# A change to a kernel

A Trainium2 kernel in Tile for eight cores. Each change is traced through the code before it is run; then its result is given, and at the end why.

## The inputs

From the reference program:

~~~python
D_MODEL = 1024
BATCH = 1
SEQ = 2048
DEPTH = 1
GRID_W = 64
HEAD_DIM = 64
ATTN_WIDTH = D_MODEL // 2
N_HEADS = ATTN_WIDTH // HEAD_DIM
N_KV_HEADS = max(1, N_HEADS // 4)
KV_WIDTH = N_KV_HEADS * HEAD_DIM
CONV_CH = D_MODEL - ATTN_WIDTH
CONV_GROUPS = 8
CONV_GROUP_DIM = CONV_CH // CONV_GROUPS
MIX_WIDTH = ATTN_WIDTH + CONV_CH
IN_COLS = ATTN_WIDTH + 2 * KV_WIDTH + 2 * CONV_CH
CONV_WIDTH = 31
FFN_CONV_WIDTH = 3
D_FF = (11 * D_MODEL // 4 + 127) // 128 * 128
ROPE_THETA = 10000.0
ROPE_FREQS = HEAD_DIM // 4
Q_BLOCK = 128
EPS = 1e-6
ALPHA = (2.0 * DEPTH) ** 0.25
BETA = (8.0 * DEPTH) ** -0.25
kernel_name = "hybrid_attn_conformer_convffn_deepnorm_adaln"
_first_inputs = setup_float32
_narrow_inputs = setup_float32
~~~

The reference program's inputs, by name, type and shape, before any split over the cores:

~~~text
x: bfloat16 [1, 2048, 1024]
c: bfloat16 [1, 1024]
w_ada: bfloat16 [1, 1024, 6144]
b_ada: bfloat16 [1, 6144]
w_in: bfloat16 [1, 1024, 1792]
q_norm_g: bfloat16 [1, 64]
k_norm_g: bfloat16 [1, 64]
conv_dw_w: bfloat16 [1, 31, 512]
conv_dw_b: bfloat16 [1, 512]
conv_ln_g: bfloat16 [1, 512]
conv_ln_b: bfloat16 [1, 512]
w_conv_pw2: bfloat16 [1, 512, 512]
attn_out_g: bfloat16 [1, 8, 64]
conv_out_g: bfloat16 [1, 8, 64]
w_o: bfloat16 [1, 1024, 1024]
ln1_g: bfloat16 [1, 1024]
ln1_b: bfloat16 [1, 1024]
w_up: bfloat16 [1, 1024, 5632]
ffn_dw_w: bfloat16 [1, 3, 5632]
ffn_dw_b: bfloat16 [1, 5632]
w_down: bfloat16 [1, 2816, 1024]
ln2_g: bfloat16 [1, 1024]
ln2_b: bfloat16 [1, 1024]
~~~

## The kernel

This version passes the check below. Parts that the changes do not touch are left out, as marked.

~~~python
from contextlib import ExitStack
import numpy as np
import concourse.bass as bass
import concourse.tile as tile
from concourse import libnrt, mybir
f32 = mybir.dt.float32
f32r = mybir.dt.float32r
bf = mybir.dt.bfloat16
AF = mybir.ActivationFunctionType
ALU = mybir.AluOpType
AX = mybir.AxisListType
PSUM = bass.MemoryType.PSUM
# ... lines 13 to 18 left out
def _tables():
    s = 2048
    inv = (10000.0 ** (-np.arange(16, dtype=np.float32) / np.float32(16))).astype(np.float32)
    t = np.arange(s)
    ar = (t // 64).astype(np.float32)[:, None] * inv
    ac = (t % 64).astype(np.float32)[:, None] * inv
    ang = np.concatenate([ar, ar, ac, ac], 1)
    ang = np.concatenate([ang, ang], 1).T
    cs = np.stack([np.cos(ang), np.sin(ang)], 1).astype(np.float32)
    rt = np.zeros((128, 128), np.float32)
    for b in range(0, 128, 32):
        for d in range(16):
            rt[b + 16 + d, b + d] = -1.0
            rt[b + d, b + 16 + d] = 1.0
    bo = np.zeros((128, 128), np.float32)
    bo[:64, :64] = 1 / 64
    bo[64:, 64:] = 1 / 64
    mk = np.ones((8, 128, 2), np.float32)
    mk[0, :, 0] = 0
    mk[7, :, 1] = 0
    id32 = np.tile(np.eye(32, dtype=np.float32), (4, 1))
    neg = np.zeros((128, 2), np.float32)
    neg[64, 0] = neg[0, 1] = -1.0
    consts = np.concatenate([np.eye(128, dtype=np.float32), rt, bo, id32, neg], 1)
    return np.ascontiguousarray(cs), np.ascontiguousarray(consts), mk
def weave(main, side, lo=0, hi=None):
    n = len(main) if hi is None else hi
    done = 0
    for i, step in enumerate(main):
        step()
        want = len(side) if i >= n - 1 else max(0, (i + 1 - lo)) * len(side) // max(1, n - lo)
        while done < want:
            side[done]()
            done += 1
    for k in range(done, len(side)):
        side[k]()
def kernel(tc, ins, outs):
    nc = tc.nc
    out = outs[0]
    PE, DVE, ACT, POOL, SP = nc.tensor, nc.vector, nc.scalar, nc.gpsimd, nc.sync
    pid = nc.partition_id()
    cs_np, const_np, mk_np = _tables()
    cs_d = nc.inline_tensor(cs_np)
    const_d = nc.inline_tensor(const_np)
    mk_d = nc.inline_tensor(mk_np)
    x = ins["x"][0]
    w_in = ins["w_in"][0].rearrange("(k p) n -> p k n", p=128)
    es = ExitStack()
    pool = lambda name, **kw: es.enter_context(tc.tile_pool(name=name, **kw))
    P = pool("pers", bufs=1)
    WU = pool("wup", bufs=3)
    W = pool("work", bufs=2)
    DR = es.enter_context(tc.tile_pool(name="dram", bufs=1, space=bass.MemoryType.DRAM))
    PS = ExitStack()
    ps = PS.enter_context(tc.tile_pool(name="ps1", bufs=1, space=PSUM))
    T = lambda shape, dt, name: P.tile(shape, dt, name=name)
    ring = {"b": ["s0", "s1", "s2"], "m": ["m0", "m1", "m2"], "x": ["x0"], "f": ["m0", "m1", "m2", "x0"], "pv": ["pv"]}
    def pt_(kind, name, shape, dt=f32):
        tag = ring[kind].pop(0)
        ring[kind].append(tag)
        return ps.tile(list(shape), dt, name=name, tag=tag, bufs=1)
    def pb(name, shape=(128, 512), dt=f32):
        return pt_("b", name, shape, dt)
    def px(name, shape=(128, 512), dt=f32):
        return pt_("x", name, shape, dt)
    MAN = ExitStack()
    MAN.enter_context(tc.manual_schedule(engines={mybir.EngineType.PE, mybir.EngineType.DVE, mybir.EngineType.Activation,
                                                  mybir.EngineType.Pool, mybir.EngineType.SP}))
    E1 = ExitStack()
    e1 = E1.enter_context(tc.tile_pool(name="e1", bufs=1, side="right"))
    E0 = ExitStack()
    e0 = E0.enter_context(tc.tile_pool(name="e0", bufs=1, side="right"))
    AT = ExitStack()
    at = AT.enter_context(tc.tile_pool(name="at", bufs=1))
    A_ = lambda shape, dt, name: at.tile(shape, dt, name=name)
    cc_t = T([128, 1], bf, "c_sb")
    SP.dma_start(out=cc_t[:], in_=ins["c"].rearrange("o p -> p o"))
    xo = T([128, 2, 1024], bf, "xo")
    wada = e0.tile([128, 2048], bf, name="wada")
    for t in range(2):
        SP.dma_start(out=xo[:, t, :], in_=x[bass.ds(pid * 256 + t * 128, 128), :])
    SP.dma_start(out=wada[:], in_=ins["w_ada"][0][:, 0:2048])
# ... lines 101 to 120 stand in the diff
    onet = T([128, 1], f32, "onet")
    DVE.memset(onet[:], 1.0)
    nhalf = T([128, 8], f32, "nhalf")
    POOL.memset(nhalf[:], -0.5)
    EG = T([128, 10, 16], bf, "EG")
    POOL.memset(EG[:], 0.0)
    ones512b = T([128, 128], bf, "ones512b")
    DVE.memset(ones512b[:], 1 / 512)
    vown = A_([128, 2, 2, 65], bf, "vown")
    DVE.memset(vown[:, :, :, 64:65], 1.0)
    mpad = A_([128, 2, 4, 65], f32r, "mpad")
    DVE.memset(mpad[:].bitcast(f32), 0.0)
    mB = A_([128, 2, 4], f32r, "mB")
    se = T([128, 1], f32, "se")
    DVE.tensor_scalar(se[:], cc_t[:], -43.0, None, op0=ALU.max)
    ACT.activation(se[:], se[:], AF.Exp, scale=-1.0)
    DVE.tensor_scalar(se[:], se[:], 1.0, None, op0=ALU.add)
    sr = T([128, 1], f32, "sr")
    DVE.reciprocal(sr[:], se[:])
    sc = T([128, 1], f32, "sc")
    DVE.tensor_tensor(sc[:], cc_t[:], sr[:], op=ALU.mult)
    shl = T([128, 2], bf, "shl")
    DVE.tensor_copy(shl[:, 0:1], sc[:])
    DVE.tensor_tensor(shl[:, 1:2], sc[:], shl[:, 0:1], op=ALU.subtract)
    KA = A_([128, 8, 256], f32r, "KA")
    KB = A_([128, 8, 256], f32r, "KB")
    qa = A_([128, 4, 256], f32r, "qa")
# ... lines 148 to 156 stand in the diff
        ve = W.tile([128, 1], f32, name="ve", bufs=3)
        rs = W.tile([128, 1], f32, name="rs", bufs=3)
        DVE.tensor_scalar(ve[0:rows, :], mv[0:rows, 1:2], EPS, None, op0=ALU.add)
        POOL.tensor_tensor(rs[0:rows, :], ve[0:rows, :], nhalf[0:rows, 0:1], op=ALU.pow)
        return mv, rs
    def stats_b(mv, rs, rows=128):
        nb = W.tile([128, 1], f32, name="nb", bufs=3)
        DVE.scalar_tensor_tensor(nb[0:rows, :], mv[0:rows, 0:1], -1.0, rs[0:rows, :], op0=ALU.mult, op1=ALU.mult)
        return nb
    def bn(st, src, h, rows=128):
        DVE.bn_stats(st[0:rows, h, :], src[:, h * 512:h * 512 + 512])
    new_st = lambda: W.tile([128, 2, 6], f32, name="st6", bufs=3)
    mod = T([128, 48], f32, "mod")
    mod1 = T([128, 16], f32, "mod1")
    vec = T([128, nrow1], f32, "vec")
    identb = T([128, 128], bf, "identb")
    def mod_mm(lo, hi, wsrc):
        n = hi - lo
        pm = (pb if lo == 0 else px)("pmod")
        for m in range(n):
            PE.matmul(pm[:, 2 * m:2 * m + 2], lhsT=wsrc[:, m * 128:m * 128 + 128], rhs=shl[:], start=True, stop=True)
        part = T([128, n], f32, f"part{lo}")
        DVE.tensor_reduce(part[:], pm[:, 0:2 * n].rearrange("p (m t) -> p m t", t=2), axis=AX.X, op=ALU.add)
        return part
    def mod_gather(lo, hi, part):
        allp = T([128, 8, hi - lo], f32, f"allp{lo}")
        with tc.collective(replica_groups=G8, shared_outs=[allp[:]], sems=1) as cc:
            cc.remote_dma_broadcast_einops(allp[:], part[:], remote_sem=cc.sems[0], repeat="R p f -> S p R f")
            cc.wait_inc(cc.sems[0], 16, acquire=[allp[:]])
        return allp
    def mod_sum(lo, hi, allp):
        DVE.tensor_reduce(mod[:, lo:hi], allp[:].rearrange("p r m -> p m r"), axis=AX.X, op=ALU.add)
        DVE.tensor_tensor(mod[:, lo:hi], mod[:, lo:hi], vec[:, lo:hi], op=ALU.add)
    xn = e0.tile([128, 2, 1024], f32r, name="xn")
    st0, st1 = new_st(), new_st()
    bn(st0, xo[:, 0, :], 0)
    bn(st0, xo[:, 0, :], 1)
    m0 = stats_a(st0)
    bn(st1, xo[:, 1, :], 0)
    nb0 = stats_b(*m0)
    ACT.activation(xn[:, 0, :], xo[:, 0, :], AF.Identity, bias=nb0[:], scale=m0[1][:])
    bn(st1, xo[:, 1, :], 1)
    m1_ = stats_a(st1)
# ... lines 200 to 246 stand in the diff
    u16 = e1.tile([128, 8, 288], bf, name="u16")
    pqk = pb("pq")
    for i, d in enumerate((0, 4, 1, 5, 2, 6, 3, 7)):
        pt = ptm[d // 2][:, d % 2, :]
        if d < 4:
            ACT.activation(u32[:, d, :], pt, AF.Identity, bias=mod[:, d:d + 1], scale=mod1[:, d:d + 1])
        else:
            DVE.tensor_scalar(u32[:, d, :], pt, mod1[:, d:d + 1], mod[:, d:d + 1], op0=ALU.mult, op1=ALU.add)
        PE.matmul(pqk[:, 0:256], lhsT=wqk[:, d, 512:640], rhs=u32[:, d, :], start=i == 0, stop=i == 7)
# ... lines 256 to 261 stand in the diff
        ACT.activation(sq[:, 0:n], pq[:, 0:n], AF.Square)
        og = off[gname]
        if n == 256:
            DVE.tensor_scalar(qg[:, 0:n], pq[:, 0:n], vec[:, og:og + 1], None, op0=ALU.mult)
# ... lines 266 to 276 stand in the diff
        if last:
            ACT.preload_act_table_set("exp_and_others")
        nt = n // 256
        v3 = lambda ap: ap[:, 0:n].rearrange("p (j t) -> p j t", t=256)
        cosb = cs[:, 0:1, :].to_broadcast([128, nt, 256])
        sinb = cs[:, 1:2, :].to_broadcast([128, nt, 256])
        t1 = qw.tile([128, 512], f32, name="t1", bufs=1)
        t2 = qw.tile([128, 512], f32, name="t2", bufs=1)
        (DVE if n == 256 else POOL).tensor_tensor(v3(t1), v3(qg[:].bitcast(f32)), cosb, op=ALU.mult)
# ... lines 286 to 329 stand in the diff
        DVE.tensor_copy(vown[:, :, :, 0:64], pvv[:])
# ... lines 331 to 339 stand in the diff
        if ch < 3:
            POOL.tensor_copy(wt[:, 0, :, 0:1], VA[:, 0, 0, 0, 0:1].unsqueeze(1).to_broadcast([128, 2, 1]))
        for vg in range(2):
            SP.dma_start(out=wt[:, :, vg, :], in_=wup[:, :, vg * 2816 + ch * 256:vg * 2816 + ch * 256 + 256])
        return wt
    wadb = wqb[:].rearrange("p k n -> p (k n)")
# ... lines 346 to 379 stand in the diff
        js = slice(jp * 2, jp * 2 + 2)
        m4 = W.tile([128, 2, 2, 4], f32, name="m4")
        def step(ji, ch):
            j = jp * 2 + ji
            mxs = [pt_("m", "mx", [128, 512]) for _ in range(2)]
            PE.matmul(mxs[0][:], lhsT=qa[0:64, j, qs],
                      rhs=KA[0:64, ch * 2:ch * 2 + 2, :].rearrange("p r t -> p (r t)"), start=True, stop=True)
            PE.matmul(mxs[1][:], lhsT=qb[64:128, j, qs],
                      rhs=KB[64:128, ch * 2:ch * 2 + 2, :].rearrange("p r t -> p (r t)"), start=True, stop=True)
            for kv in range(2):
                DVE.tensor_reduce(m4[:, ji, kv, ch:ch + 1], mxs[kv][:], axis=AX.X, op=ALU.max)
            if ji == 1 and ch == 3:
                DVE.tensor_reduce(mpad[:, qt, js, 64], m4[:, :, 0, :], axis=AX.X, op=ALU.max)
                DVE.tensor_reduce(mB[:, qt, js], m4[:, :, 1, :], axis=AX.X, op=ALU.max)
        def rows():
            pmx = px("pmx", (128, 4, 128))
            for ji in range(2):
                PE.matmul(pmx[0:65, ji, :], lhsT=mpad[:, qt, jp * 2 + ji, :], rhs=ident, start=True, stop=True)
            for ji in range(2):
                PE.matmul(pmx[0:1, 2 + ji, :], lhsT=mB[:, qt, jp * 2 + ji:jp * 2 + ji + 1], rhs=ident, start=True, stop=True)
# ... lines 400 to 438 stand in the diff
    e2 = E2.enter_context(tc.tile_pool(name="e2", bufs=1, side="right"))
    E3 = ExitStack()
    e3 = E3.enter_context(tc.tile_pool(name="e3", bufs=1, side="right"))
    wpw = e3.tile([128, 4, 512], bf, name="wpw")
    for c in range(2):
        for r in range(2):
            SP.dma_start(out=wpw[64 * c:64 * c + 64, 2 * r:2 * r + 2, :],
                         in_=ins["w_conv_pw2"][0].rearrange("(u c r i) n -> c r i u n", u=2, c=2, r=2)[c, r])
    wo = e2.tile([128, 8, 1024], bf, name="wo")
    wo_d = ins["w_o"][0]
    SP.dma_start(out=wo[:, 4:8, :], in_=wo_d[512:1024, :].rearrange("(k p) n -> p k n", p=128))
    for kv in range(2):
        SP.dma_start(out=wo[kv * 64:kv * 64 + 64, 0:4, :],
                     in_=wo_d[kv * 256:kv * 256 + 256, :].rearrange("(j d) n -> d j n", d=64))
    hc = e3.tile([128, 4, 256], bf, name="hc")
    pc = []
    def conv_begin():
        ring["m"] = ["m0", "m1", "m2"]
        ring["m"].pop()
        pc.append(px("pc0", (128, 2, 256)))
        pc.append(ps.tile([128, 2, 256], f32, name="pc1", tag="m2", bufs=1))
    def conv_end():
        for r in range(2):
            for u in range(2):
                q = 2 * r + u
                o_ = off["conv_dw_b"] + q
                if r:
                    DVE.tensor_scalar(hc[:, q, :], pc[r][:, u, :], vec[:, o_:o_ + 1], None, op0=ALU.add)
                else:
                    ACT.activation(hc[:, q, :], pc[r][:, u, :], AF.Identity, bias=vec[:, o_:o_ + 1])
        ring["m"] = ["m0", "m1", "m2"]
    def taps(u, lo, hi):
        for t in range(lo, hi):
            for c in range(2):
                for r in range(2):
                    PE.matmul(pc[r][64 * c:64 * c + 64, u, :], lhsT=dgw[64 * r:64 * r + 64, 2 * u + c, t, :],
                              rhs=hT[64 * r:64 * r + 64, 2 * u + c, 1 + t:257 + t], start=t == 0, stop=t == 30,
                              tile_position=(64 * r, 64 * c))
    cuts = [0, 4, 8, 12, 16, 20, 24, 28, 31]
    conv = [conv_begin] + [lambda u=u, i=i: taps(u, cuts[i], cuts[i + 1]) for u in range(2) for i in range(8)]
    def gates():
        mod_sum(16, 48, allp1)
        DVE.tensor_scalar(mod1[:, 8:16], mod[:, 32:40], 1.0, None, op0=ALU.add)
        gcol = T([128, 2, 8], f32r, "gcol")
        DVE.tensor_copy(gcol[:, 0, :], mod[:, 16:24])
        DVE.tensor_copy(gcol[:, 1, :], mod[:, 40:48])
        pgt = px("pgt", (16, 128))
        PE.transpose(pgt[:].bitcast(f32r), gcol[:].rearrange("p a b -> p (a b)"), ident)
        grow = T([16, 128], bf, "grow")
        ACT.copy(grow[:], pgt[:])
        gdram = DR.tile([16, 128], bf, name="gdram")
        SP.dma_start(out=gdram[:], in_=grow[:])
        SP.dma_start(out=gate[:].rearrange("p a b -> p (a b)"),
                     in_=gdram[:].rearrange("a b -> (a b)").partition_broadcast(128))
    gate = T([128, 2, 1024], bf, "gate")
    gb = e2.tile([128, 4, 1024], bf, name="gb")
    rows2 = e3.tile([88, 2, 128], bf, name="rows2")
    wd0 = e2.tile([128, 11, 1024], bf, name="wd0")
    wdd = ins["w_down"][0].rearrange("(k p) n -> p k n", p=128)
    def late_loads():
        for i, n in enumerate(("ln1_g", "ln1_b", "ln2_g", "ln2_b")):
            SP.dma_start(out=gb[:, i, :], in_=ins[n][0].partition_broadcast(128))
        SP.dma_start(out=rows2[0:44, 0, :], in_=ins["ffn_dw_b"][0].rearrange("(r p) -> r p", p=128))
        for i, (a, b) in enumerate([(44, 0), (0, 1), (44, 1)]):
            SP.dma_start(out=rows2[a:a + 44, b, :], in_=ins["ffn_dw_w"][0, i, :].rearrange("(r p) -> r p", p=128))
        SP.dma_start(out=wd0[:], in_=wdd[:, 0:11, :])
    def wo_scale(k, h):
        hs_ = slice(h * 512, h * 512 + 512)
        POOL.tensor_tensor(wo[:, k, hs_], wo[:, k, hs_], gate[:, 0, hs_], op=ALU.mult)
    cen = e3.tile([128, 4, 256], bf, name="cen")
    csq = e3.tile([128, 4, 256], bf, name="csq")
    hs = e3.tile([128, 4, 256], bf, name="hs")
    V = {}
    def c_mean():
        V["mu"] = px("pmu")
        for g in range(4):
            PE.matmul(V["mu"][:, 0:256], lhsT=ones512b[:], rhs=hc[:, g, :], start=g == 0, stop=g == 3)
    def c_cen(g):
        DVE.tensor_tensor(cen[:, g, :], hc[:, g, :], V["mu"][:, 0:256], op=ALU.subtract)
        ACT.activation(csq[:, g, :], cen[:, g, :], AF.Square)
    def c_var():
        pva = px("pva", (128, 2))
        for t in range(2):
            for g in range(4):
                PE.matmul(pva[:, t:t + 1], lhsT=csq[:, g, t * 128:t * 128 + 128], rhs=ones512b[:, 0:1], start=g == 0, stop=g == 3)
        va = e3.tile([128, 2], f32, name="va")
        DVE.tensor_scalar(va[:], pva[:], EPS, None, op0=ALU.add)
        V["vr"] = e3.tile([128, 2], f32, name="vr")
        POOL.tensor_tensor(V["vr"][:], va[:], nhalf[:, 0:2], op=ALU.pow)
    def c_bc():
        V["rs"] = prs = px("prs", (128, 256))
        for t in range(2):
            dg = e3.tile([128, 128], bf, name="dgt", bufs=2)
            DVE.tensor_scalar(dg[:], identb[:], V["vr"][:, t:t + 1], None, op0=ALU.mult)
            PE.matmul(prs[:, t * 128:t * 128 + 128], lhsT=onesb[:], rhs=dg[:], start=True, stop=True)
        V["rsb"] = e3.tile([128, 256], bf, name="rsb")
        ACT.copy(V["rsb"][:], prs[:])
    def c_norm(g):
        cn = e3.tile([128, 256], bf, name="cn", bufs=2)
        POOL.tensor_tensor(cn[:], cen[:, g, :], V["rsb"][:], op=ALU.mult)
        hn = e3.tile([128, 256], bf, name="hn", bufs=2)
        og, ob = off["conv_ln_g"] + g, off["conv_ln_b"] + g
        DVE.tensor_scalar(hn[:], cn[:], vec[:, og:og + 1], vec[:, ob:ob + 1], op0=ALU.mult, op1=ALU.add)
        sg = e3.tile([128, 256], f32, name="sgc", bufs=2)
        ACT.activation(sg[:], cn[:], AF.Tanh, scale=vech[:, g:g + 1], bias=vech[:, 4 + g:5 + g])
        V[g] = (hn, sg)
    def c_silu(g):
        hn, sg = V[g]
        DVE.scalar_tensor_tensor(hs[:, g, :], sg[:], 1.0, hn[:], op0=ALU.add, op1=ALU.mult)
    conv_ln = [c_mean] + [lambda g=g: c_cen(g) for g in range(4)] + [c_var, lambda: None, c_bc, lambda: c_norm(0), lambda: c_norm(1),
               lambda: (c_silu(0), c_norm(2)), lambda: (c_silu(1), c_norm(3)), lambda: (c_silu(2), c_silu(3))]
    def pw_a(t):
        V["pw"] = pw = px("ppw")
        for k in range(4):
            PE.matmul(pw[:], lhsT=hs[:, k, t * 128:t * 128 + 128], rhs=wpw[:, k, :], start=k == 0, stop=k == 3)
        V["yw"] = yw = e3.tile([128, 512], f32, name="yw")
        V["sq"] = sq = e3.tile([128, 512], f32, name="sqw")
        ACT.activation(sq[:], pw[:], AF.Square)
        DVE.tensor_copy(yw[:], pw[:])
    def pw_b(t):
        ss = e3.tile([128, 8], f32, name="wss")
        DVE.tensor_reduce(ss[:], V["sq"][:].rearrange("p (g d) -> p g d", d=64), axis=AX.X, op=ALU.add)
        DVE.tensor_scalar(ss[:], ss[:], 1 / 64, 4 * EPS, op0=ALU.mult, op1=ALU.add)
        V["wr"] = wr = e3.tile([128, 8], f32, name="wrr")
        POOL.tensor_tensor(wr[:], ss[:], nhalf[:], op=ALU.pow)
    def pw_c(t):
        V["yn"] = yn = e3.tile([128, 512], bf, name="yn")
        DVE.tensor_tensor(yn[:].rearrange("p (g d) -> p g d", d=64), V["yw"][:].rearrange("p (g d) -> p g d", d=64),
                          V["wr"][:].unsqueeze(2).to_broadcast([128, 8, 64]), op=ALU.mult)
    def pw_d(t):
        ptt = px("pty", (128, 4, 128), bf)
        for g in range(4):
            PE.transpose(ptt[:, g, :], V["yn"][:, g * 128:g * 128 + 128], identb[:])
        for g in range(4):
            og = off["conv_out_g"] + g
            ACT.activation(mixT[:, 4 + g, t * 128:t * 128 + 128], ptt[:, g, :], AF.Copy, scale=vec[:, og:og + 1])
# ... lines 575 to 578 left out
    def attend(qt, jp):
        qs = slice(qt * 128, qt * 128 + 128)
        js = slice(jp * 2, jp * 2 + 2)
        po = pt_("pv", "po", [128, 2, 2, 65], f32)
        pts = {}
        D = {}
        def step(kt):
            if kt < 16:
                pst = pb("pst")
                for kv, (KK, qq) in enumerate(((KA, qa), (KB, qb))):
                    PE.matmul(pst[:, kv * 256:kv * 256 + 256], lhsT=KK[:, kt // 2, (kt % 2) * 128:(kt % 2) * 128 + 128],
                              rhs=qq[:, js, qs], start=True, stop=True)
                pt = W.tile([128, 2, 2, 128], bf, name="pT", tag="pT", bufs=6)
                ACT.activation(pt[:].rearrange("p a b c -> p (a b c)"), pst[:], AF.Exp, scale=0.125)
                pts[kt] = pt
            if kt >= LAG:
                k2 = kt - LAG
                pt = pts.pop(k2)
                for kv in range(2):
                    for ji in range(2):
                        PE.matmul(po[:, kv, ji, :], lhsT=pt[:, kv, ji, :], rhs=VA[:, k2 // 2, k2 % 2, kv, :],
                                  start=(k2 == 0 and kv == 0 and ji == 0), stop=(k2 == 15 and kv == 1 and ji == 1),
                                  skip_group_check=True)
        def fa():
            D["osb"] = osb = W.tile([128, 2, 2, 65], f32, name="osb")
            ACT.copy(osb[:], po[:])
            D["sq"] = sq = W.tile([128, 2, 2, 65], f32, name="osq")
            ACT.activation(sq[:], osb[:], AF.Square)
        def fb():
            sq = D["sq"]
            ss = W.tile([128, 2, 2], f32, name="oss")
            DVE.tensor_reduce(ss[:], sq[:, :, :, 0:64], axis=AX.X, op=ALU.add)
            l2 = W.tile([128, 2, 2], f32, name="ol2")
            DVE.tensor_scalar(l2[:], sq[:, :, :, 64], EPS, None, op0=ALU.mult)
            DVE.scalar_tensor_tensor(ss[:], ss[:], 1 / 64, l2[:], op0=ALU.mult, op1=ALU.add)
            D["rr"] = rr = W.tile([128, 2, 2], f32, name="orr")
            POOL.tensor_tensor(rr[:].rearrange("p a b -> p (a b)"), ss[:].rearrange("p a b -> p (a b)"), nhalf[:, 0:4],
                               op=ALU.pow)
        def fc():
            ot = W.tile([128, 2, 2, 64], bf, name="ot")
            DVE.tensor_tensor(ot[:].rearrange("p j v d -> p v j d"), D["osb"][:, :, :, 0:64],
                              D["rr"][:].unsqueeze(3).to_broadcast([128, 2, 2, 64]), op=ALU.mult)
            ptt = px("ptt", (128, 2, 128), bf)
            for ji in range(2):
                PE.transpose(ptt[:, ji, :], ot[:, ji, :, :].rearrange("p v d -> p (v d)"), identb[:])
            for ji in range(2):
                og = off["attn_out_g"] + jp * 2 + ji
                ACT.activation(mixT[:, jp * 2 + ji, qs], ptt[:, ji, :], AF.Copy, scale=vec[:, og:og + 1])
        return [lambda kt=kt: step(kt) for kt in range(16 + LAG)], [fa, fb, lambda: None, fc]
    x1 = T([128, 2, 1024], bf, "x1")
    u2 = T([128, 8, 258], bf, "u2")
    def res_ln(psum, resid, gi, dst):
# ... lines 631 to 633 left out
        st = new_st()
        H = lambda h: slice(h * 512, h * 512 + 512)
        def half(h):
            DVE.scalar_tensor_tensor(y[:, H(h)], resid[:, H(h)], ALPHA, psum[h][:], op0=ALU.mult, op1=ALU.add)
            DVE.bn_stats(st[:, h, :], y[:, H(h)])
        def stats():
            R["m"] = stats_a(st)
        def norm():
            mv, rs = R["m"]
            nb = stats_b(mv, rs)
            ACT.activation(xb[:, H(0)], y[:, H(0)], AF.Identity, bias=nb[:], scale=rs[:])
            DVE.tensor_scalar(xb[:, H(1)], y[:, H(1)], mv[:, 0:1], rs[:], op0=ALU.subtract, op1=ALU.mult)
        def aff(h):
            DVE.tensor_tensor(xb[:, H(h)], xb[:, H(h)], gb[:, gi, H(h)], op=ALU.mult)
            DVE.tensor_tensor(dst[h][:], xb[:, H(h)], gb[:, gi + 1, H(h)], op=ALU.add)
        return half, stats, norm, aff
    def post(qt):
        qs = slice(qt * 128, qt * 128 + 128)
        pw = [pt_("m", "pwo", [128, 512]) for _ in range(2)]
        half, stats, norm, aff = res_ln(pw, xo[:, qt, :], 0, [x1[:, qt, 0:512], x1[:, qt, 512:1024]])
        R = {}
        def mm(n, ks):
            for k in ks:
                PE.matmul(pw[n][:], lhsT=mixT[:, k, qs], rhs=wo[:, k, n * 512:n * 512 + 512], start=k == 4, stop=k == 3)
        def aff_bn(h):
            aff(h)
            if h == 1:
                R["st"] = new_st()
            bn(R["st"], x1[:, qt, :], h)
        def st2():
            R["m"] = stats_a(R["st"])
        def norm2():
# ... lines 666 to 668 left out
            ACT.activation(x2[:, 0:512], x1[:, qt, 0:512], AF.Identity, bias=nb[:], scale=rs[:])
            DVE.tensor_scalar(x2[:, 512:1024], x1[:, qt, 512:1024], mv[:, 0:1], rs[:], op0=ALU.subtract, op1=ALU.mult)
            R["pt"] = pt_("m", "pu2", [128, 8, 128], bf)
        def tr(ds):
            for d in ds:
                PE.transpose(R["pt"][:, d, :], R["x2"][:, d * 128:d * 128 + 128], identb[:])
            for d in ds:
                dst = u2[:, d, 1 + qt * 128:129 + qt * 128]
                if d % 2:
                    DVE.tensor_scalar(dst, R["pt"][:, d, :], mod1[:, 8 + d:9 + d], mod[:, 24 + d:25 + d], op0=ALU.mult, op1=ALU.add)
                else:
                    ACT.activation(dst, R["pt"][:, d, :], AF.Identity, bias=mod[:, 24 + d:25 + d], scale=mod1[:, 8 + d:9 + d])
# ... lines 681 to 706 left out
    PM.close()
    MAN = ExitStack()
    MAN.enter_context(tc.manual_schedule(engines={mybir.EngineType.PE, mybir.EngineType.DVE, mybir.EngineType.Activation,
                                                  mybir.EngineType.Pool, mybir.EngineType.SP}))
    fv = T([128, 2, 88], f32, "fv")
    pfv = px("pf", (128, 2, 128), bf)
    for i in range(2):
        PE.transpose(pfv[:, i, 0:88], rows2[:, i, :], identb[0:88, 0:88])
# ... lines 715 to 718 left out
    PS.close()
    ed = T([128, 2, 8], bf, "ed")
# ... lines 721 to 726 left out
    DVE.tensor_copy(u2[:, :, 0], EG[:, bass.ds(pid, 1), 8:16].rearrange("p o f -> p (o f)"))
    DVE.tensor_copy(u2[:, :, 257], EG[:, bass.ds(pid + 2, 1), 0:8].rearrange("p o f -> p (o f)"))
    AT.close()
    E3.close()
    F = ExitStack()
    cpool = F.enter_context(tc.tile_pool(name="cp", bufs=1, side="right"))
    fs = F.enter_context(tc.tile_pool(name="fs", bufs=1))
    pf = F.enter_context(tc.tile_pool(name="ps2", bufs=1, space=PSUM))
    wd1 = fs.tile([128, 11, 1024], bf, name="wd1")
    SP.dma_start(out=wd1[:], in_=wdd[:, 11:22, :])
    Cs = [cpool.tile([128, 7, 1024], bf, name=f"C{qt}") for qt in range(2)]
    wds = lambda k: (wd0, wd1)[k // 11][:, k % 11, :]
    for k in range(22):
        POOL.tensor_tensor(wds(k), wds(k), gate[:, 1, :], op=ALU.mult)
    MAN.close()
    act = fs.tile([128, 22, 256], bf, name="act")
    for ch in range(11):
        wt = wts[ch] if ch < 3 else load_wu(ch)
        for s in range(2):
            c = ch * 2 + s
            res = []
            for vg in (1, 0):
                pu = pf.tile([128, 512], f32, name="pu", tag="pu", bufs=4)
                for k in range(8):
                    PE.matmul(pu[:, 0:258], lhsT=wt[:, k, vg, s * 128:s * 128 + 128], rhs=u2[:, k, :], start=k == 0, stop=k == 7)
# ... lines 752 to 754 left out
                ACT.activation(t[:], pu[:, 0:256], AF.Identity, bias=w(-1), scale=w(0))
                t2 = fs.tile([128, 256], f32, name="tc2", tag="tc2", bufs=4)
                DVE.scalar_tensor_tensor(t2[:], pu[:, 1:257], w(1), t[:], op0=ALU.mult, op1=ALU.add)
                t3 = fs.tile([128, 256], bf, name="tc3", tag="tc3", bufs=4)
                DVE.scalar_tensor_tensor(t3[:], pu[:, 2:258], w(2), t2[:], op0=ALU.mult, op1=ALU.add)
# ... lines 760 to 762 left out
            DVE.tensor_tensor(act[:, c, :], ge[:], res[1][:], op=ALU.mult)
            if c >= 8:
                z = c - 8
                DVE.tensor_scalar(Cs[z // 7][:, z % 7, :], act[:, c, 0:1].to_broadcast([128, 1024]), 0.0, None, op0=ALU.mult)
# ... lines 767 to 769 left out
    for qt in range(2):
        pd = []
        for n in range(2):
            pdn = pf.tile([128, 512], f32, name="pd", tag="pd", bufs=4)
            pd.append(pdn)
            for k in range(22):
                PE.matmul(pdn[:], lhsT=act[:, k, qt * 128:qt * 128 + 128], rhs=wds(k)[:, n * 512:n * 512 + 512],
# ... lines 777 to 786 left out
        for h in (1, 0):
            SP.dma_start(out=out4[qt][:, 0, h * 512:h * 512 + 512], in_=zo[h][:])
        for arm in tc.SwitchCoreId([mybir.EngineType.Pool], n=512):
# ... lines 790 to 796 left out
            for h in (1, 0):
                sem = cc.sems[2 * qt + h]
                if r:
                    mask = libnrt.get_dma_mask_from_physical(arm.pa.phys, dst.phys)
                    cc.remote_dma(C[:, r - 1, h * 512:h * 512 + 512], zo[h][:], remote_sem=sem, pid=dst.pnc,
# ... lines 802 to 805 left out
        for h in (1, 0):
            SP.dma_start(out=out4[qt][:, 1:8, h * 512:h * 512 + 512], in_=C[:, :, h * 512:h * 512 + 512])
    CCS.close()
    F.close()
    E2.close()
    es.close()
~~~

## The check

Each version is built for the chip and then run in the instruction-level simulator with its race detector on. The run must end, and the outputs must be finite and agree with the reference within bounds. A version can fail by a data race, a semaphore race, a deadlock, NaN or inf, wrong values, a read of memory that it has not written, or a refusal by the build. The simulator fills memory that was never written with NaN and refuses most reads of bytes that still belong to an earlier tile. Tile gives a tile its slot at its first write; tiles of one tag take their slots in the order in which the code first writes them, while other ready work may be reordered; a deadlock over slots is found when the kernel is built.

## Change 1, to the kernel above

~~~diff
--- before.py
+++ after.py
@@ -101,20 +101,40 @@
     cf = T([128, 418], f32r, "cf")
     POOL.dma_start(out=cf[:], in_=const_d[:, :])
     ident, rotT, bones, id32 = cf[:, 0:128], cf[:, 128:256], cf[:, 256:384], cf[:, 384:416]
+    rows1 = e1.tile([128, 128], bf, name="rows1")
+    off = {"b_ada": 0, "q_norm_g": 48, "k_norm_g": 49}
+    SP.dma_start(out=rows1[0:48, :], in_=ins["b_ada"][0].rearrange("(r p) -> r p", p=128))
+    xh = e1.tile([32, 1024], bf, name="xh")
+    SP.dma_start(out=xh[0:16, :], in_=x[bass.ds(((pid + 7) % 8) * 256 + 240, 16), :])
+    SP.dma_start(out=xh[16:32, :], in_=x[bass.ds(((pid + 1) % 8) * 256, 16), :])
     wkv = e1.tile([128, 8, 256], bf, name="wkv")
     SP.dma_start(out=wkv[:], in_=w_in[:, :, 512:768])
     wqb = e1.tile([128, 8, 512], bf, name="wqb")
     SP.dma_start(out=wqb[:, 0:4, :], in_=w_in[:, 0:4, 0:512])
-    rows1 = e1.tile([128, 128], bf, name="rows1")
-    off = {"b_ada": 0, "q_norm_g": 48, "k_norm_g": 49}
-    SP.dma_start(out=rows1[0:48, :], in_=ins["b_ada"][0].rearrange("(r p) -> r p", p=128))
     for n in ("q_norm_g", "k_norm_g"):
         for kv in range(2):
-            SP.dma_start(out=rows1[off[n]:off[n] + 1, kv * 64:kv * 64 + 64], in_=ins[n][0:1, :])
-    xh = e1.tile([32, 1024], bf, name="xh")
-    SP.dma_start(out=xh[0:16, :], in_=x[bass.ds(((pid + 7) % 8) * 256 + 240, 16), :])
-    SP.dma_start(out=xh[16:32, :], in_=x[bass.ds(((pid + 1) % 8) * 256, 16), :])
+            ACT.dma_start(out=rows1[off[n]:off[n] + 1, kv * 64:kv * 64 + 64], in_=ins[n][0:1, :])
+    cdw = e1.tile([31, 512], bf, name="cdw")
+    ACT.dma_start(out=cdw[:], in_=ins["conv_dw_w"][0])
+    o = 64
+    for n in ("conv_dw_b", "conv_ln_g", "conv_ln_b"):
+        off[n] = o
+        for r in range(2):
+            (ACT if n == "conv_dw_b" else SP).dma_start(
+                out=rows1[o + 2 * r:o + 2 * r + 2, :].rearrange("u (c i) -> u c i", i=64),
+                in_=ins[n][0].rearrange("(u c r i) -> r u c i", u=2, c=2, r=2)[r])
+        o += 4
+    off["attn_out_g"] = o
+    for kv in range(2):
+        SP.dma_start(out=rows1[o:o + 4, kv * 64:kv * 64 + 64], in_=ins["attn_out_g"][0, kv * 4:kv * 4 + 4, :])
+    o += 4
+    off["conv_out_g"] = o
+    SP.dma_start(out=rows1[o:o + 4, :], in_=ins["conv_out_g"][0].rearrange("(r k) d -> r (k d)", k=2))
     nrow1 = 84
+    mk = T([128, 2], f32, "mk")
+    SP.dma_start(out=mk[:], in_=mk_d[bass.ds(pid, 1), :, :].rearrange("o p f -> (o p) f"))
+    cs = A_([128, 2, 256], f32, "cs")
+    SP.dma_start(out=cs[:], in_=cs_d[:, :, bass.ds(pid * 256, 256)])
     ACT.preload_act_table_set("natural_log_exp_and_others")
     epst = T([128, 1], f32, "epst")
     DVE.memset(epst[:], EPS)
@@ -148,9 +168,6 @@
     qb = A_([128, 4, 256], f32r, "qb")
     POOL.memset(qa[64:128].bitcast(f32), 0.0)
     POOL.memset(qb[0:64].bitcast(f32), 0.0)
-    zb = lambda lo, c: cf[lo:lo + 64, c:c + 1].bitcast(f32).unsqueeze(2).to_broadcast([64, 8, 256])
-    ACT.copy(KA[64:128, :, :], zb(64, 416))
-    ACT.copy(KB[0:64, :, :], zb(0, 417))
     def stats_a(st, rows=128):
         mv = W.tile([128, 2], f32, name="mv", bufs=3)
         DVE.bn_aggr(mv[0:rows, :], st[0:rows, :, :].rearrange("p a b -> p (a b)"))
@@ -200,47 +217,40 @@
     part0 = mod_mm(0, 16, wada)
     nb1 = stats_b(*m1_)
     ACT.activation(xn[:, 1, :], xo[:, 1, :], AF.Identity, bias=nb1[:], scale=m1_[1][:])
+    DVE.tensor_copy(identb[:], ident.bitcast(f32))
+    sth = new_st()
+    bn(sth, xh[:], 0, 32)
+    bn(sth, xh[:], 1, 32)
+    mh, rh = stats_a(sth, 32)
     allp0 = mod_gather(0, 16, part0)
-    DVE.tensor_copy(identb[:], ident.bitcast(f32))
+    zb = lambda lo, c: cf[lo:lo + 64, c:c + 1].bitcast(f32).unsqueeze(2).to_broadcast([64, 8, 256])
+    ACT.copy(KA[64:128, :, :], zb(64, 416))
+    ACT.copy(KB[0:64, :, :], zb(0, 417))
+    ptm = [pt_("f", "ptr", [128, 2, 256]) for _ in range(4)]
+    def x_tr(t):
+        for d in range(8):
+            PE.transpose(ptm[d // 2][:, d % 2, t * 128:128 + t * 128].bitcast(f32r), xn[:, t, d * 128:d * 128 + 128], ident)
+    x_tr(0)
     pv = pb("pvec", (128, 128), bf)
     PE.transpose(pv[:, 0:50], rows1[0:50, :], identb[0:50, 0:50])
-    DVE.tensor_copy(vec[:, 0:50], pv[:, 0:50])
-    ptm = [pt_("f", "ptr", [128, 2, 256]) for _ in range(4)]
-    for t in range(2):
-        for d in range(8):
-            PE.transpose(ptm[d // 2][:, d % 2, t * 128:128 + t * 128].bitcast(f32r), xn[:, t, d * 128:d * 128 + 128], ident)
+    x_tr(1)
+    pv2 = pt_("pv", "pvec2", [128, 5, 128], bf)
+    PE.transpose(pv2[:, 4, 0:nrow1 - 64], rows1[64:nrow1, :], identb[64:nrow1, 64:nrow1])
+    for g in range(4):
+        PE.transpose(pv2[:, g, 0:31], cdw[:, g * 128:g * 128 + 128], identb[0:31, 0:31])
     wqk = e1.tile([128, 8, 640], f32r, name="wqk")
-    DVE.tensor_copy(wqk[:, :, 512:640], wkv[:, :, 0:128])
     def cast(eng, kh, kv):
-        ks = slice(kh * 4, kh * 4 + 4)
         for k in range(kh * 4, kh * 4 + 4, 2):
             eng.tensor_copy(wqk[:, k:k + 2, 0:512].rearrange("p k (j c) -> p k j c", c=128)[:, :, :, kv * 64:kv * 64 + 64],
                             wqb[:, k:k + 2, kv * 256:kv * 256 + 256].rearrange("p k (j d) -> p k j d", d=64))
-    cast(DVE, 0, 0)
-    cast(DVE, 0, 1)
+    DVE.tensor_copy(vec[:, 0:50], pv[:, 0:50])
+    DVE.tensor_copy(wqk[:, :, 512:640], wkv[:, :, 0:128])
+    cast(POOL, 0, 0)
+    cast(POOL, 0, 1)
     mod_sum(0, 16, allp0)
     DVE.tensor_scalar(mod1[:, 0:8], mod[:, 8:16], 1.0, None, op0=ALU.add)
     DVE.tensor_copy(wqb[:, 4, 0:1], mod[:, 0:1])
     SP.dma_start(out=wqb[:, 4:8, :], in_=w_in[:, 4:8, 0:512])
-    cs = A_([128, 2, 256], f32, "cs")
-    SP.dma_start(out=cs[:], in_=cs_d[:, :, bass.ds(pid * 256, 256)])
-    mk = T([128, 2], f32, "mk")
-    SP.dma_start(out=mk[:], in_=mk_d[bass.ds(pid, 1), :, :].rearrange("o p f -> (o p) f"))
-    o = 64
-    for n in ("conv_dw_b", "conv_ln_g", "conv_ln_b"):
-        off[n] = o
-        for r in range(2):
-            SP.dma_start(out=rows1[o + 2 * r:o + 2 * r + 2, :].rearrange("u (c i) -> u c i", i=64),
-                         in_=ins[n][0].rearrange("(u c r i) -> r u c i", u=2, c=2, r=2)[r])
-        o += 4
-    off["attn_out_g"] = o
-    for kv in range(2):
-        SP.dma_start(out=rows1[o:o + 4, kv * 64:kv * 64 + 64], in_=ins["attn_out_g"][0, kv * 4:kv * 4 + 4, :])
-    o += 4
-    off["conv_out_g"] = o
-    SP.dma_start(out=rows1[o:o + 4, :], in_=ins["conv_out_g"][0].rearrange("(r k) d -> r (k d)", k=2))
-    cdw = e1.tile([31, 512], bf, name="cdw")
-    SP.dma_start(out=cdw[:], in_=ins["conv_dw_w"][0])
     wglu = e1.tile([128, 8, 1024], bf, name="wglu")
     SP.dma_start(out=wglu[:, :, 512:1024], in_=w_in[:, :, 1280:1792])
     u32 = e1.tile([128, 8, 256], f32r, name="u32")
@@ -256,6 +266,9 @@
     E0.close()
     QW = ExitStack()
     qw = QW.enter_context(tc.tile_pool(name="qw", bufs=1, side="right"))
+    xhn = e1.tile([32, 1024], bf, name="xhn")
+    kown = A_([128, 256], f32r, "kown")
+    VA = A_([128, 8, 2, 2, 65], bf, "VA")
     def qk_a(pq, n, gname):
         sq = qw.tile([128, 512], f32r, name="sq", bufs=2)
         qg = qw.tile([128, 512], f32r, name="qg", bufs=2)
@@ -266,11 +279,13 @@
         else:
             ACT.activation(qg[:, 0:n], pq[:, 0:n], AF.Copy, scale=vec[:, og:og + 1])
         return sq, qg
-    def qk_b(sq, qg, n, last=False):
+    def qk_p(sq, qg, n):
         pms = pb("pms")
         PE.matmul(pms[:, 0:n], lhsT=bones, rhs=sq[:, 0:n], start=True, stop=True)
         pr = pb("prot")
         PE.matmul(pr[:, 0:n], lhsT=rotT, rhs=qg[:, 0:n], start=True, stop=True)
+        return qg, pms, pr
+    def qk_b(qg, pms, pr, n, last=False):
         lg = qw.tile([128, 512], f32, name="lg", bufs=1)
         ACT.activation(lg[:, 0:n], pms[:, 0:n], AF.Ln, bias=epst[:])
         ACT.activation(lg[:, 0:n], lg[:, 0:n], AF.Exp, scale=-0.5)
@@ -286,44 +301,75 @@
         DVE.tensor_tensor(v3(t2), v3(pr), sinb, op=ALU.mult)
         DVE.tensor_tensor(t2[:, 0:n], t2[:, 0:n], t1[:, 0:n], op=ALU.add)
         return t2, lg
-    xhn = e1.tile([32, 1024], bf, name="xhn")
-    kown = A_([128, 256], f32r, "kown")
+    def q_mm(pq, jj, ks, js=(0, 1)):
+        for k in ks:
+            for j in js:
+                PE.matmul(pq[:, j * 256:j * 256 + 256], lhsT=wqk[:, k, (jj * 2 + j) * 128:(jj * 2 + j) * 128 + 128],
+                          rhs=u32[:, k, :], start=k == 0 and j == js[0], stop=k == 7, skip_group_check=True)
+    def q_fin(jj, t2, lg):
+        for q, lo in ((qa, 0), (qb, 64)):
+            h = slice(lo, lo + 64)
+            DVE.tensor_tensor(q[h, jj * 2:jj * 2 + 2, :].rearrange("p j t -> p (j t)"), t2[h, :], lg[h, :], op=ALU.mult)
+    hT = A_([128, 4, 288], bf, "hT")
+    ring["g"] = ["x0", "pv", "s0", "s1", "s2"]
+    sgs, pgs, pas = {}, {}, {}
+    def glu_g(g):
+        pgs[g] = pt_("g", "pgg", [128, 512])
+        for k in range(8):
+            c0 = 512 + g * 128
+            PE.matmul(pgs[g][:, 0:288], lhsT=wglu[:, k, c0:c0 + 128], rhs=u16[:, k, :], start=k == 0, stop=k == 7)
+    def glu_t(g):
+        sgs[g] = qw.tile([128, 288], f32, name="sg", bufs=2)
+        ACT.activation(sgs[g][:], pgs[g][:, 0:288], AF.Tanh, scale=0.5)
+    def glu_a(g):
+        pas[g] = pt_("g", "pga", [128, 512])
+        for k in range(8):
+            PE.matmul(pas[g][:, 0:288], lhsT=wglu[:, k, g * 128:g * 128 + 128], rhs=u16[:, k, :], start=k == 0, stop=k == 7)
+    def glu_h(g):
+        DVE.scalar_tensor_tensor(hT[:, g, :], sgs[g][:], 1.0, pas[g][:, 0:288], op0=ALU.add, op1=ALU.mult)
+    for c in range(2):
+        DVE.tensor_copy(u16[:, 4 * c:4 * c + 4, 16:272], u32[:, 4 * c:4 * c + 4, :].bitcast(f32))
+    sq, qg = qk_a(pqk, 256, "k_norm_g")
     cast(POOL, 1, 0)
-    sq, qg = qk_a(pqk, 256, "k_norm_g")
-    t2, lg = qk_b(sq, qg, 256)
+    cast(POOL, 1, 1)
+    pq0 = pt_("f", "pq0", [128, 512])
+    ks_ = qk_p(sq, qg, 256)
+    DVE.tensor_scalar(xhn[:], xh[:], mh[0:32, 0:1], rh[0:32, :], op0=ALU.subtract, op1=ALU.mult)
+    q_mm(pq0, 0, range(4))
+    t2, lg = qk_b(*ks_, 256)
     DVE.tensor_tensor(kown[:], t2[:, 0:256], lg[:, 0:256], op=ALU.mult)
     DVE.tensor_copy(wglu[:, 0, 0:1], kown[:, 0:1])
     SP.dma_start(out=wglu[:, :, 0:256], in_=w_in[:, :, 768:1024])
     SP.dma_start(out=wglu[:, :, 256:512], in_=w_in[:, :, 1024:1280])
-    cast(DVE, 1, 1)
-    VA = A_([128, 8, 2, 2, 65], bf, "VA")
-    def q_proj(jj):
-        pq = pb("pq")
-        for j in range(2):
-            for k in range(8):
-                PE.matmul(pq[:, j * 256:j * 256 + 256], lhsT=wqk[:, k, (jj * 2 + j) * 128:(jj * 2 + j) * 128 + 128],
-                          rhs=u32[:, k, :], start=k == 0, stop=k == 7)
-        return qk_a(pq, 512, "q_norm_g")
-    def q_fin(jj, s):
-        t2, lg = qk_b(*s, 512, jj == 1)
-        for q, lo in ((qa, 0), (qb, 64)):
-            h = slice(lo, lo + 64)
-            DVE.tensor_tensor(q[h, jj * 2:jj * 2 + 2, :].rearrange("p j t -> p (j t)"), t2[h, :], lg[h, :], op=ALU.mult)
+    ph = pb("phalo", (128, 8, 32), bf)
+    for d in range(8):
+        PE.transpose(ph[:, d, :], xhn[:, d * 128:d * 128 + 128], identb[0:32, 0:32])
+    ht = qw.tile([128, 8, 32], bf, name="ht", tag="ht", bufs=1)
+    b3 = lambda ap: ap.unsqueeze(2).to_broadcast([128, 8, 32])
+    DVE.tensor_tensor(ht[:], ph[:], b3(mod1[:, 0:8]), op=ALU.mult)
+    DVE.tensor_tensor(ht[:], ht[:], b3(mod[:, 0:8]), op=ALU.add)
+    DVE.tensor_scalar(u16[:, :, 0:16], ht[:, :, 0:16], mk[:, 0:1], None, op0=ALU.mult)
+    DVE.tensor_scalar(u16[:, :, 272:288], ht[:, :, 16:32], mk[:, 1:2], None, op0=ALU.mult)
+    id64b = T([128, 64], bf, "id64b")
+    DVE.tensor_tensor(id64b[:], identb[:, 0:64], identb[:, 64:128], op=ALU.add)
+    cw = A_([128, 4, 31], bf, "cw")
+    DVE.tensor_scalar(cw[:], pv2[:, 0:4, 0:31], 0.5, None, op0=ALU.mult)
+    DVE.tensor_copy(vec[:, 64:nrow1], pv2[:, 4, 0:nrow1 - 64])
+    vech = T([128, 8], f32, "vech")
+    DVE.tensor_scalar(vech[:], vec[:, off["conv_ln_g"]:off["conv_ln_g"] + 8], 0.5, None, op0=ALU.mult)
+    onesb = T([128, 128], bf, "onesb")
+    DVE.memset(onesb[:], 1.0)
+    dgw = A_([128, 4, 31, 64], bf, "dgw")
+    def dg(g, lo, hi):
+        POOL.tensor_tensor(dgw[:, g, lo:hi], id64b[:].unsqueeze(1).to_broadcast([128, hi - lo, 64]),
+                           cw[:, g, lo:hi].unsqueeze(2).to_broadcast([128, hi - lo, 64]), op=ALU.mult)
     with tc.collective(replica_groups=G8, shared_outs=[KA[0:64, :, :], KB[64:128, :, :], VA[:]], sems=2) as cc:
         cc.remote_dma_broadcast_einops(KA[0:64, :, :], kown[0:64, :], remote_sem=cc.sems[0], repeat="R p f -> S p R f")
         cc.remote_dma_broadcast_einops(KB[64:128, :, :], kown[64:128, :], remote_sem=cc.sems[0],
                                        repeat="R p f -> S p R f")
-        s0 = q_proj(0)
-        for c in range(4):
-            DVE.tensor_copy(u16[:, 2 * c:2 * c + 2, 16:272], u32[:, 2 * c:2 * c + 2, :].bitcast(f32))
-        sth = new_st()
-        bn(sth, xh[:], 0, 32)
-        bn(sth, xh[:], 1, 32)
-        mh, rh = stats_a(sth, 32)
-        s1 = q_proj(1)
-        q_fin(0, s0)
-        DVE.tensor_scalar(xhn[:], xh[:], mh[0:32, 0:1], rh[0:32, :], op0=ALU.subtract, op1=ALU.mult)
-        pvv = pt_("pv", "pvv", [128, 2, 2, 64], f32)
+        q_mm(pq0, 0, range(4, 8))
+        sq0, qg0 = qk_a(pq0, 512, "q_norm_g")
+        pvv = pt_("b", "pvv", [128, 2, 2, 64])
         for t in range(2):
             for k in range(8):
                 PE.matmul(pvv[:, t], lhsT=u16[:, k, 16 + t * 128:144 + t * 128], rhs=wkv[:, k, 128:256], start=k == 0, stop=k == 7)
@@ -331,9 +377,23 @@
         cc.remote_dma_broadcast_einops(VA[:].rearrange("p r a b c -> p r (a b c)"),
                                        vown[:].rearrange("p a b c -> p (a b c)"),
                                        remote_sem=cc.sems[1], repeat="R p f -> S p R f")
-        q_fin(1, s1)
+        pq1 = pt_("f", "pq1", [128, 512])
+        q_mm(pq1, 1, range(8), (0,))
+        p0 = qk_p(sq0, qg0, 512)
+        q_mm(pq1, 1, range(8), (1,))
+        t2, lg = qk_b(*p0, 512)
+        q_fin(0, t2, lg)
+        glu_g(0)
+        sq1, qg1 = qk_a(pq1, 512, "q_norm_g")
+        p1 = qk_p(sq1, qg1, 512)
+        t2, lg = qk_b(*p1, 512, True)
+        glu_t(0)
+        glu_g(1)
+        glu_t(1)
+        dg(0, 0, 16)
         cc.wait_inc(cc.sems[0], 32, acquire=[KA[0:64, :, :], KB[64:128, :, :]])
         cc.wait_inc(cc.sems[1], 16, acquire=[VA[:]])
+    fin1 = lambda: q_fin(1, t2, lg)
     wup = ins["w_up"][0].rearrange("(k p) n -> p k n", p=128)
     def load_wu(ch):
         wt = WU.tile([128, 8, 2, 256], bf, name="wu", tag="wu", bufs=3)
@@ -346,34 +406,9 @@
     POOL.tensor_copy(wadb[:, 0:1], VA[:, 0, 0, 0, 0:1])
     SP.dma_start(out=wadb, in_=ins["w_ada"][0][:, 2048:6144])
     wts = [load_wu(ch) for ch in range(3)]
-    MAN.close()
-    ph = pt_("pv", "phalo", [128, 8, 32], bf)
-    for d in range(8):
-        PE.transpose(ph[:, d, :], xhn[:, d * 128:d * 128 + 128], identb[0:32, 0:32])
-    ht = qw.tile([128, 8, 32], bf, name="ht", tag="ht", bufs=1)
-    b3 = lambda ap: ap.unsqueeze(2).to_broadcast([128, 8, 32])
-    DVE.tensor_tensor(ht[:], ph[:], b3(mod1[:, 0:8]), op=ALU.mult)
-    DVE.tensor_tensor(ht[:], ht[:], b3(mod[:, 0:8]), op=ALU.add)
-    DVE.tensor_scalar(u16[:, :, 0:16], ht[:, :, 0:16], mk[:, 0:1], None, op0=ALU.mult)
-    DVE.tensor_scalar(u16[:, :, 272:288], ht[:, :, 16:32], mk[:, 1:2], None, op0=ALU.mult)
-    pv = pt_("pv", "pvec2", [128, 5, 128], bf)
-    pv4 = px("pvec3", (128, 128), bf)
-    PE.transpose(pv4[:, 0:nrow1 - 64], rows1[64:nrow1, :], identb[64:nrow1, 64:nrow1])
-    for g in range(4):
-        PE.transpose(pv[:, g, 0:31], cdw[:, g * 128:g * 128 + 128], identb[0:31, 0:31])
-    DVE.tensor_copy(vec[:, 64:nrow1], pv4[:, 0:nrow1 - 64])
-    cw = A_([128, 4, 31], bf, "cw")
-    DVE.tensor_scalar(cw[:], pv[:, 0:4, 0:31], 0.5, None, op0=ALU.mult)
-    vech = T([128, 8], f32, "vech")
-    DVE.tensor_scalar(vech[:], vec[:, off["conv_ln_g"]:off["conv_ln_g"] + 8], 0.5, None, op0=ALU.mult)
-    id64b = T([128, 64], bf, "id64b")
-    DVE.tensor_tensor(id64b[:], identb[:, 0:64], identb[:, 64:128], op=ALU.add)
-    onesb = T([128, 128], bf, "onesb")
-    POOL.memset(onesb[:], 1.0)
-    dgw = A_([128, 4, 31, 64], bf, "dgw")
-    for g in range(4):
-        POOL.tensor_tensor(dgw[:, g], id64b[:].unsqueeze(1).to_broadcast([128, 31, 64]),
-                           cw[:, g, :].unsqueeze(2).to_broadcast([128, 31, 64]), op=ALU.mult)
+    dg(0, 16, 31)
+    for g in range(1, 4):
+        dg(g, 0, 31)
     mixT = T([128, 8, 256], bf, "mixT")
     def smax(qt, jp):
         qs = slice(qt * 128, qt * 128 + 128)
@@ -400,39 +435,36 @@
             ACT.copy(qa[64:65, js, qs], pmx[64:65, 0:2, :])
             ACT.copy(qb[0:1, js, qs], pmx[0:1, 2:4, :])
         return [lambda a=a, b=b: step(a, b) for a in range(2) for b in range(4)], rows
-    hT = A_([128, 4, 288], bf, "hT")
-    glu = []
-    sgs = {}
-    def glu_g(g):
-        pg_ = pb("pgg")
-        for k in range(8):
-            c0 = 512 + g * 128
-            PE.matmul(pg_[:, 0:288], lhsT=wglu[:, k, c0:c0 + 128], rhs=u16[:, k, :], start=k == 0, stop=k == 7)
-        sg = qw.tile([128, 288], f32, name="sg", bufs=2)
-        ACT.activation(sg[:], pg_[:, 0:288], AF.Tanh, scale=0.5)
-        sgs[g] = sg
-    pas = {}
-    def glu_a(g):
-        pas[g] = pb("pga")
-        for k in range(8):
-            PE.matmul(pas[g][:, 0:288], lhsT=wglu[:, k, g * 128:g * 128 + 128], rhs=u16[:, k, :], start=k == 0, stop=k == 7)
-    def glu_h(g):
-        DVE.scalar_tensor_tensor(hT[:, g, :], sgs[g][:], 1.0, pas[g][:, 0:288], op0=ALU.add, op1=ALU.mult)
-    glu = [lambda: glu_g(0), lambda: glu_a(0), lambda: glu_g(1), lambda: (glu_h(0), glu_a(1)), lambda: glu_g(2),
-           lambda: (glu_h(1), glu_a(2)), lambda: glu_g(3), lambda: (glu_h(2), glu_a(3))]
     S0, R0 = smax(0, 0)
     S1, R1 = smax(0, 1)
     S2, R2 = smax(1, 0)
     S3, R3 = smax(1, 1)
-    glu[0]()
     S0[0]()
-    for i in range(1, 8):
-        S0[i]()
-        glu[i]()
+    glu_a(0)
+    S0[1]()
+    fin1()
+    glu_h(0)
+    glu_g(2)
+    S0[2]()
+    glu_t(2)
+    glu_a(1)
+    S0[3]()
+    glu_h(1)
+    glu_g(3)
+    S0[4]()
+    glu_t(3)
+    glu_a(2)
+    S0[5]()
+    glu_h(2)
+    glu_a(3)
+    S0[6]()
+    S0[7]()
+    ring["b"] = ["s0", "s1", "s2"]
     part1 = mod_mm(16, 48, wadb)
     allp1 = mod_gather(16, 48, part1)
     R0()
     glu_h(3)
+    MAN.close()
     QW.close()
     E1.close()
     E2 = ExitStack()
~~~

### Trace

1. Hunks in order.
- Loads: `rows1`, `xh`, `cdw`, `mk` and `cs` move forward. Some go to the ACT queue. `off` is filled early.
- The `zb` copies into `KA[64:128]` and `KB[0:64]` move later.
- `identb` and the halo statistics move up. Four `ptm` banks, `pvec` (s-ring) and `pvec2` (tag pv) are written before the casts. `pvec3` is removed.
- `qk_b` is split into `qk_p` and `qk_b`.
- `q_mm`, `q_fin`, `ring["g"]` and the glu functions are new or moved. Halo, `cw`, `vech` and `dg` come before the KV collective.
- Inside the collective: `pvv` moves to the b ring, `pq1` uses m1, and `glu_g(0)`, `glu_g(1)` and `dg(0,0,16)` join. The waits for 32 and 16 stay.
- `fin1` is deferred; the smax/glu weave is hand-written; `MAN.close()` moves after `R0()`.

2. Loads. Rows 0..47 are b_ada, 48 and 49 the norms, 64..75 the three conv vectors, 76..79 `attn_out_g`, 80..83 `conv_out_g`, so `nrow1 = 84` fits. ACT and SP write disjoint rows of `rows1`. Rows 50..63 are unwritten, and the transposes read only `rows1[0:50, :]` and `rows1[64:nrow1, :]`. `cs` and `mk` are filled before `qk_b` and the halo masks read them.

3. Is `xhn` fed in time? `bn(sth, ...)` and `mh, rh = stats_a(sth, 32)` come before it. `st6`, `mv` and `rs` have 3 buffers, used by `st0`, `st1`, `sth`; no fourth is made before `xhn` reads `mh` and `rh`. Closed by that count.

4. `KA`/`KB` copies: `ACT.copy(KA[64:128, :, :], zb(64, 416))` writes the partitions that the collective does not fill, and still precedes smax.

5. PSUM tags, first trips. b ring: pmod s0, pvec s1, pq s2, then k's pms s0 and prot s1, phalo s2, pvv s0, p0's pms s1 and prot s2, p1's pms s0 and prot s1. f ring: ptm m0, m1, m2, x0, then pq0 m0, pq1 m1. Each previous holder's last reader is issued earlier: for example phalo's `DVE.tensor_tensor(ht[:], ph[:], ...)` stands before p0's `qk_p` that reuses s2.

6. g ring: pgg0 x0, pgg1 pv, pga0 s0, pgg2 s1, pga1 s2, pgg3 x0, pga2 pv, pga3 s0. pgg1 follows both reads of `pv2` (`cw`, `vec`). pgg3 follows `glu_t(0)`, pga2 follows `glu_t(1)`, pga3 follows `glu_h(0)`. `sg` has 2 buffers: `glu_t(2)` follows `glu_h(0)` and `glu_t(3)` follows `glu_h(1)`. Then pmod and pmx take x0 after `glu_t(3)`. No cycle over slots.

7. Accumulation. `start=k == 0 and j == js[0]` with js (0,1): one start at k=0, j=0 clears the bank, so j=1's first matmul finds clear bits and overwrites. k=4..7 add. For `pq1`, j=0 runs to k=7 and only then does (1,) start: bits are cleared, j=0's data stays. Sound.

8. `fin1` deferred: `S0` and `R0` use j 0 and 1, while `fin1` writes `qa`/`qb` at j 2..3. `t2` and `lg` are bound by the p1 call and not rebound before `fin1()`. p1's `qk_b` follows `q_fin(0, ...)`, so the single buffers are free.

9. `pv2`, the new packing. The lines are `pv2 = pt_("pv", "pvec2", [128, 5, 128], bf)`, then `PE.transpose(pv2[:, 4, 0:nrow1 - 64], rows1[64:nrow1, :], identb[64:nrow1, 64:nrow1])`, then four times `PE.transpose(pv2[:, g, 0:31], cdw[:, g * 128:g * 128 + 128], identb[0:31, 0:31])`. Size: 5·128·2 = 1280 B, one bank. Slot 4 starts at byte 1024, columns disjoint from slots 0..3. The odd count 31 zeroes element 31, which nobody reads.

10. Which rows of the array do these use? The first has K = 20 with operands starting at partition 64, so its row tile starts at 64. The `cdw` ones have K = 31 from partition 0, a row tile at 0 that ends below 64. All output 128 partitions, so all four quadrants of one bank are written from two different row tiles. The removed code kept them apart: `pv4 = px("pvec3", (128, 128), bf)` took x0 for the rows at 64, while `cdw` went to tag pv.

11. Does anything order them? Both are TensorE writes in one queue. The Trainium skill's PSUM page says different row tiles may not access one bank at the same time, that nothing in the ISA prevents it, and that such overlapping writes raise a collision or give wrong sums. The tensor-engine page says matmuls on different row groups run concurrently, starting about 4 ns apart, so queue order does not separate them. Tile orders these two TensorE instructions, which write one tile, by queue only. The only waits are on the `rows1` and `cdw` loads, and neither waits for the other's transpose. The two stand adjacent on PE (`rows1[64:nrow1]`, then `cdw` g=0) with no instruction between. Disjoint columns do not help, since the collision goes by bank and quadrant.

12. Do other places repeat this? `taps` uses row tiles 64·r but separate banks `pc[r]`. smax uses `mxs[0]` for partitions 0..63 and `mxs[1]` for 64..127. Both keep the rule; `pv2` alone breaks it.

13. Remaining places. The halo writes u16 columns 0..15 and 272..287 before `glu_g(0)`, and 16..271 come from `u32`. `dg` covers g=0 as 0..16 and 16..31, then g=1..3 in full. `cw`, `id64b` and `onesb` are written before their readers. Semaphore totals are unchanged: KA and KB broadcasts 32, VA 16. `wadb` overlays `wqb` after all casts. `MAN.close()` later only fixes an order in which each wait has an earlier producer.

14. Weighing: tags, semaphores, accumulation and deferred writes close. The open fault is the `pv2` bank, written by transposes from row tiles 64 and 0 with nothing ordering them: a PSUM bank conflict, expected early in the run. The forecast is a data race.

Verdict before the run: it fails with a data race (chance of passing: 14 in 100).

### Result

The version failed with a data race.

~~~text
concourse.bass_interp.WorkerRaceCondition: Worker process crashed during simulation: 1 (exit code 1), 2 (exit code 1), 3 (exit code 1), 4 (exit code 1), 5 (exit code 1), 6 (exit code 1), 7 (exit code 1), 8 (exit code 1)
Worker 1 raised bass_rust.PsumBankConflict: PSUM bank conflict (core 0): PE WRITE(pvec2_287) and the earlier PE WRITE(pvec2_287) both use PSUM bank 6, partitions 0-31, and nothing orders them: the earlier instruction is PE instruction #52 and engine PE is only synchronized with PE instructions through #32. PSUM collision: two Tensor Engine matmuls from different row tiles (stationary operands at SBUF partitions 64 and 0, tiling mode 32x128) write the same PSUM bank quadrant (partitions 0-127 and 0-127) without ordering. The PE array runs different row tiles of one tiling mode concurrently; on  [cut]
Prior Instruction I-288 :  PE Matmult out=[dt.bfloat16@pvec2_287_set+512:[[640, 128], [1, 20]]] in=[dt.bfloat16@identb_202_set+8256:[[128, 20], [1, 20]], dt.bfloat16@rows1_138_set+8192:[[128, 20], [1, 128]]] start_tensor_calc=True stop_tensor_calc=True is_transpose=True tile_size=(32, 128) tile_position=(64, 0) ldweights=False  layer=timed_kernel
Current Instruction I-289 :  PE Matmult out=[dt.bfloat16@pvec2_287_set:[[640, 128], [1, 31]]] in=[dt.bfloat16@identb_202_set:[[128, 31], [1, 31]], dt.bfloat16@cdw_151_set:[[512, 31], [1, 128]]] start_tensor_calc=True stop_tensor_calc=True is_transpose=True tile_size=(32, 128) tile_position=(0, 0) ldweights=False  layer=timed_kernel
Prior Instruction Traceback:
File "kernel.py", line 238, in kernel
PE.transpose(pv2[:, 4, 0:nrow1 - 64], rows1[64:nrow1, :], identb[64:nrow1, 64:nrow1])
~~~

## Trying a fix

Steps 10 to 12 found this. The prior I-288, PE instruction #52, writes slot 4 of pvec2_287 from row tile 64; the current I-289 writes slot 0 from row tile 0, both in PSUM bank 6. The two groups need separate banks, and x0 is free after ptm[3] is read.

~~~diff
--- before.py
+++ after.py
@@ -235,6 +235,5 @@
     PE.transpose(pv[:, 0:50], rows1[0:50, :], identb[0:50, 0:50])
     x_tr(1)
-    pv2 = pt_("pv", "pvec2", [128, 5, 128], bf)
-    PE.transpose(pv2[:, 4, 0:nrow1 - 64], rows1[64:nrow1, :], identb[64:nrow1, 64:nrow1])
+    pv2 = pt_("pv", "pvec2", [128, 4, 128], bf)
     for g in range(4):
         PE.transpose(pv2[:, g, 0:31], cdw[:, g * 128:g * 128 + 128], identb[0:31, 0:31])
@@ -355,5 +354,7 @@
     cw = A_([128, 4, 31], bf, "cw")
     DVE.tensor_scalar(cw[:], pv2[:, 0:4, 0:31], 0.5, None, op0=ALU.mult)
-    DVE.tensor_copy(vec[:, 64:nrow1], pv2[:, 4, 0:nrow1 - 64])
+    pv4 = px("pvec3", (128, 128), bf)
+    PE.transpose(pv4[:, 0:nrow1 - 64], rows1[64:nrow1, :], identb[64:nrow1, 64:nrow1])
+    DVE.tensor_copy(vec[:, 64:nrow1], pv4[:, 0:nrow1 - 64])
     vech = T([128, 8], f32, "vech")
     DVE.tensor_scalar(vech[:], vec[:, off["conv_ln_g"]:off["conv_ln_g"] + 8], 0.5, None, op0=ALU.mult)
~~~

Tag pv now holds only transposes of row tile 0, and pvec3 on x0 only the one of row tile 64. The slot wait needs the DVE reads of ptm[3], issued earlier; pgg0 takes x0 after the copy into vec, also issued earlier, so no cycle arises. The other rings keep their order and no bank is added. vech still follows vec. The remaining risk is a later fault that the early stop hid. Chance of passing: 82 in 100.

The patched version passed the check.

The patched version passed, which confirms the separation in the simulator; it was not run on a chip. It cures the fault and gives up the five-slot packing and the early place of the rows transpose, which now stands after the `ph` transposes and waits for the reads of `ptm[3]`. "need separate banks" is too strong: a wait would also do. "Tag pv now holds only" overlooks later `pgg1`, `pga2` and `po`. No other printed place needs mending.

## Why change 1 failed

The Trainium skill's PSUM page gives the deciding rule: different row tiles may not write one bank × quadrant at the same time, and software has to keep them apart. Before the change, `pv4 = px("pvec3", (128, 128), bf)` gave the rows at partition 64 a bank of their own. The page measures such matmul writes as error 1004 or silently wrong sums; this pair was not run on a chip.

The trace in hindsight. The forecast of a data race was right, by the right cause. Steps 9 to 11 decided it, and they hold.

The pass of the patched version agrees, for the simulator, with what steps 5 to 8 and 13 closed on tags, accumulation, deferred writes and the later `MAN.close()`. Step 5's list for the s-ring still holds, because `pvec3` takes x0, between `ptm[3]` and `pgg0` of step 6. No second fault showed.

To carry over. When a change merges small transposes or matmuls into one PSUM tile, compare the start partitions of their stationary operands: different row tiles of one tiling mode writing the same bank and quadrant need separate banks, or a wait or an explicit drain between them, whatever their columns or queue order.
